# New column split for the last down projection, final norm and stores; the second weight block's high/low split moved from GpSimd to ScalarE and VectorE at start-up

A Trainium2 kernel in raw Bass, reviewed for correctness before it was run.

## The reference

~~~python
import math
import jax
import jax.numpy as jnp
from jax import lax
import numpy as np
D_MODEL = 1024
BATCH = 1
SEQ = 1024
DEPTH = 2
DEC_BATCH = 8
DEC_SEQ = 8
PAST_LEN = 8192
PAGE_SIZE = 128
N_EVEN = (DEPTH + 1) // 2
N_ODD = DEPTH // 2
RET_HEADS = 4
RET_DK = D_MODEL // 16
RET_DV = D_MODEL // 8
RET_KEY = RET_HEADS * RET_DK
RET_VALUE = RET_HEADS * RET_DV
RET_CHUNK = 128
ROPE_BASE = 10000.0
LRU_WIDTH = D_MODEL // 2
LRU_BLOCKS = 8
LRU_BLOCK = LRU_WIDTH // LRU_BLOCKS
CONV_W = 4
LRU_C = 8.0
GLA_HEADS = 4
GLA_KEY = D_MODEL // 2
GLA_VALUE = D_MODEL
GLA_DK = GLA_KEY // GLA_HEADS
GLA_DV = GLA_VALUE // GLA_HEADS
GLA_RANK = 16
GLA_TAU = 16.0
GLA_CHUNK = 64
D_FF = 4 * D_MODEL
EPS = 1e-6
EVEN_IN = 2 * RET_KEY + 2 * RET_VALUE + 2 * LRU_WIDTH
EVEN_SPLITS = (RET_KEY, 2 * RET_KEY, 2 * RET_KEY + RET_VALUE, 2 * RET_KEY + 2 * RET_VALUE,
               2 * RET_KEY + 2 * RET_VALUE + LRU_WIDTH)
EVEN_MIX = RET_VALUE + LRU_WIDTH
ODD_IN = 2 * GLA_KEY + 2 * GLA_VALUE + GLA_RANK
ODD_SPLITS = (GLA_KEY, 2 * GLA_KEY, 2 * GLA_KEY + GLA_VALUE, 2 * GLA_KEY + 2 * GLA_VALUE)
kernel_name = 'hybrid_retention_rglru_gla_decode_step'
def rmsnorm(x, g):
    xf = x.astype(jnp.float32)
    y = xf * lax.rsqrt(jnp.mean(xf * xf, axis=-1, keepdims=True) + EPS)
    return (y * g.astype(jnp.float32)).astype(x.dtype)
def head_rms(x):
    return x * lax.rsqrt(jnp.mean(x * x, axis=-1, keepdims=True) + EPS)
def rope(x, pos):
    half = x.shape[-1] // 2
    inv = ROPE_BASE ** (-jnp.arange(half, dtype=jnp.float32) / half)
    ang = pos.astype(jnp.float32)[:, None] * inv[None, :]
    cos = jnp.cos(ang)[None, :, None, :]
    sin = jnp.sin(ang)[None, :, None, :]
    x1, x2 = x[..., :half], x[..., half:]
    return jnp.concatenate([x1 * cos - x2 * sin, x1 * sin + x2 * cos], axis=-1)
def retention_chunked(q, k, v, s0):
    B, T, H, _ = q.shape
    C = math.gcd(T, RET_CHUNK)
    n = T // C
    lg = jnp.log1p(-jnp.exp2(-5.0 - jnp.arange(H, dtype=jnp.float32)))
    idx = jnp.arange(C, dtype=jnp.float32)
    rel = idx[:, None] - idx[None, :]
    decay_mask = jnp.where(rel[None] >= 0, jnp.exp(jnp.maximum(rel, 0.0)[None] * lg[:, None, None]), 0.0)
    q_decay = jnp.exp((idx + 1.0)[:, None] * lg[None, :])
    k_decay = jnp.exp((C - 1.0 - idx)[:, None] * lg[None, :])
    chunk_decay = jnp.exp(C * lg)
    def split(a):
        return a.reshape(B, n, C, H, a.shape[-1]).transpose(1, 0, 2, 3, 4)
    def step(s, blk):
        qc, kc, vc = blk
        scores = jnp.einsum('bihd,bjhd->bhij', qc, kc) * decay_mask[None]
        o = (jnp.einsum('bhij,bjhe->bihe', scores, vc)
             + jnp.einsum('bihd,bhde->bihe', qc * q_decay[None, :, :, None], s))
        s = (s * chunk_decay[None, :, None, None]
             + jnp.einsum('bjhd,bjhe->bhde', kc * k_decay[None, :, :, None], vc))
        return s, o
    s, o = lax.scan(step, s0, (split(q), split(k), split(v)))
    return o.transpose(1, 0, 2, 3, 4).reshape(B, T, H, -1), s
def gla_chunked(q, k, v, log_a, s0):
    B, T, H, _ = q.shape
    C = math.gcd(T, GLA_CHUNK)
    n = T // C
    causal = jnp.tril(jnp.ones((C, C), dtype=bool))
    def split(a):
        return a.reshape(B, n, C, H, a.shape[-1]).transpose(1, 0, 2, 3, 4)
    def step(s, blk):
        qc, kc, vc, gc = blk
        b = jnp.cumsum(gc, axis=1)
        diff = b[:, :, None] - b[:, None, :]
        w = jnp.exp(jnp.where(causal[None, :, :, None, None], diff, -jnp.inf))
        scores = jnp.einsum('bihd,bjhd,bijhd->bhij', qc, kc, w)
        o = (jnp.einsum('bhij,bjhe->bihe', scores, vc)
             + jnp.einsum('bihd,bhde->bihe', qc * jnp.exp(b), s))
        b_last = b[:, -1]
        s = (s * jnp.exp(b_last)[..., None]
             + jnp.einsum('bjhd,bjhe->bhde', kc * jnp.exp(b_last[:, None] - b), vc))
        return s, o
    s, o = lax.scan(step, s0, (split(q), split(k), split(v), split(log_a)))
    return o.transpose(1, 0, 2, 3, 4).reshape(B, T, H, -1), s
def causal_conv(x, buf, w, bias):
    T = x.shape[1]
    full = jnp.concatenate([buf, x], axis=1)
    out = bias[None, None, :] + full[:, 0:T] * w[0]
    for i in range(1, CONV_W):
        out = out + full[:, i:i + T] * w[i]
    return out, full[:, -(CONV_W - 1):]
def rg_lru(x, h0, reset, w_a, b_a, w_i, b_i, lam):
    B, T, W = x.shape
    xb = x.reshape(B, T, LRU_BLOCKS, LRU_BLOCK)
    r = jax.nn.sigmoid(jnp.einsum('btnc,ncd->btnd', xb, w_a.astype(jnp.float32)).reshape(B, T, W) + b_a.astype(jnp.float32))
    i = jax.nn.sigmoid(jnp.einsum('btnc,ncd->btnd', xb, w_i.astype(jnp.float32)).reshape(B, T, W) + b_i.astype(jnp.float32))
    log_a = -LRU_C * r * jax.nn.softplus(-lam.astype(jnp.float32))
    a = jnp.exp(log_a)
    mult = jnp.where(reset[None, :, None], 1.0, jnp.sqrt(-jnp.expm1(2.0 * log_a)))
    b = mult * (i * x)
    b = b.at[:, 0].add(a[:, 0] * h0)
    def combine(lhs, rhs):
        a1, b1 = lhs
        a2, b2 = rhs
        return a1 * a2, a2 * b1 + b2
    _, h = lax.associative_scan(combine, (a, b), axis=1)
    return h, h[:, -1]
def even_mixer(h, pos, ret_s, lru_h, conv_buf, w_in, w_out, conv_w, conv_b, w_a, b_a, w_i, b_i, lam):
    B, T, _ = h.shape
    proj = (h @ w_in).astype(jnp.float32)
    q, k, v, g, xr, xg = jnp.split(proj, EVEN_SPLITS, axis=-1)
    q = rope(q.reshape(B, T, RET_HEADS, RET_DK), pos)
    k = rope(k.reshape(B, T, RET_HEADS, RET_DK), pos) * (RET_DK ** -0.5)
    v = v.reshape(B, T, RET_HEADS, RET_DV)
    ret_o, ret_new = retention_chunked(q, k, v, ret_s.astype(jnp.float32))
    ret_out = jax.nn.silu(g) * head_rms(ret_o).reshape(B, T, RET_VALUE)
    xc, conv_new = causal_conv(xr, conv_buf.astype(jnp.float32), conv_w.astype(jnp.float32), conv_b.astype(jnp.float32))
    hr, lru_new = rg_lru(xc, lru_h.astype(jnp.float32), pos == 0, w_a, b_a, w_i, b_i, lam)
    lru_out = hr * jax.nn.gelu(xg)
    mix = jnp.concatenate([ret_out, lru_out], axis=-1).astype(h.dtype) @ w_out
    return mix, ret_new.astype(ret_s.dtype), lru_new.astype(lru_h.dtype), conv_new.astype(conv_buf.dtype)
def odd_mixer(h, gla_s, w_in, w_gate2, b_gate, norm_w, w_out):
    B, T, _ = h.shape
    proj = (h @ w_in).astype(jnp.float32)
    q, k, v, r, glr = jnp.split(proj, ODD_SPLITS, axis=-1)
    q = q.reshape(B, T, GLA_HEADS, GLA_DK) * (GLA_DK ** -0.5)
    k = k.reshape(B, T, GLA_HEADS, GLA_DK)
    v = v.reshape(B, T, GLA_HEADS, GLA_DV)
    gate_logit = glr @ w_gate2.astype(jnp.float32) + b_gate.astype(jnp.float32)
    log_a = (jax.nn.log_sigmoid(gate_logit) / GLA_TAU).reshape(B, T, GLA_HEADS, GLA_DK)
    o, s_new = gla_chunked(q, k, v, log_a, gla_s.astype(jnp.float32))
    o = head_rms(o) * norm_w.astype(jnp.float32)
    mix = (jax.nn.silu(r) * o.reshape(B, T, GLA_VALUE)).astype(h.dtype) @ w_out
    return mix, s_new.astype(gla_s.dtype)
def trunk(x, pos, ret_s, lru_h, conv_buf, gla_s, norm_mix, norm_mlp, norm_final,
          w_in_even, w_out_even, conv_w, conv_b, lru_w_a, lru_b_a, lru_w_i, lru_b_i, lru_lambda,
          w_in_odd, gla_w_gate2, gla_b_gate, gla_norm, w_out_odd, w_up, w_down):
    rets, lrus, convs, glas = [], [], [], []
    for layer in range(DEPTH):
        h = rmsnorm(x, norm_mix[layer])
        if layer % 2 == 0:
            e = layer // 2
            m, rs, lh, cb = even_mixer(h, pos, ret_s[e], lru_h[e], conv_buf[e], w_in_even[e], w_out_even[e],
                                       conv_w[e], conv_b[e], lru_w_a[e], lru_b_a[e], lru_w_i[e], lru_b_i[e],
                                       lru_lambda[e])
            rets.append(rs)
            lrus.append(lh)
            convs.append(cb)
        else:
            o = layer // 2
            m, gs = odd_mixer(h, gla_s[o], w_in_odd[o], gla_w_gate2[o], gla_b_gate[o], gla_norm[o], w_out_odd[o])
            glas.append(gs)
        x = x + m
        h = rmsnorm(x, norm_mlp[layer])
        x = x + jnp.square(jax.nn.relu(h @ w_up[layer])) @ w_down[layer]
    y = rmsnorm(x, norm_final)
    return y, jnp.stack(rets), jnp.stack(lrus), jnp.stack(convs), jnp.stack(glas)
def setup_inputs(seed: int = 0) -> dict:
    key = jax.random.key(seed)
    ks = jax.random.split(key, 28)
    def nrm(k, shape, scale):
        return jax.random.normal(k, shape, jnp.float32) * scale
    radius = jax.random.uniform(ks[20], (N_EVEN, LRU_WIDTH), jnp.float32, 0.9, 0.999)
    return {
        'x_prompt': nrm(ks[0], (BATCH, SEQ, D_MODEL), 1.0),
        'x_sample': nrm(ks[1], (DEC_BATCH, DEC_SEQ, D_MODEL), 1.0),
        'state_ret': nrm(ks[2], (N_EVEN, DEC_BATCH, RET_HEADS, RET_DK, RET_DV), 0.1),
        'state_lru': nrm(ks[3], (N_EVEN, DEC_BATCH, LRU_WIDTH), 0.5),
        'state_conv': nrm(ks[4], (N_EVEN, DEC_BATCH, CONV_W - 1, LRU_WIDTH), 1.0),
        'state_gla': nrm(ks[5], (N_ODD, DEC_BATCH, GLA_HEADS, GLA_DK, GLA_DV), 0.1),
        'norm_mix': 1.0 + nrm(ks[6], (DEPTH, D_MODEL), 0.02),
        'norm_mlp': 1.0 + nrm(ks[7], (DEPTH, D_MODEL), 0.02),
        'norm_final': 1.0 + nrm(ks[8], (D_MODEL,), 0.02),
        'w_in_even': nrm(ks[9], (N_EVEN, D_MODEL, EVEN_IN), D_MODEL ** -0.5),
        'w_out_even': nrm(ks[10], (N_EVEN, EVEN_MIX, D_MODEL), EVEN_MIX ** -0.5),
        'conv_w': nrm(ks[11], (N_EVEN, CONV_W, LRU_WIDTH), CONV_W ** -0.5),
        'conv_b': nrm(ks[12], (N_EVEN, LRU_WIDTH), 0.02),
        'lru_w_a': nrm(ks[13], (N_EVEN, LRU_BLOCKS, LRU_BLOCK, LRU_BLOCK), LRU_BLOCK ** -0.5),
        'lru_b_a': nrm(ks[14], (N_EVEN, LRU_WIDTH), 0.02),
        'lru_w_i': nrm(ks[15], (N_EVEN, LRU_BLOCKS, LRU_BLOCK, LRU_BLOCK), LRU_BLOCK ** -0.5),
        'lru_b_i': nrm(ks[16], (N_EVEN, LRU_WIDTH), 0.02),
        'lru_lambda': jnp.log(radius) - jnp.log1p(-radius),
        'w_in_odd': nrm(ks[17], (N_ODD, D_MODEL, ODD_IN), D_MODEL ** -0.5),
        'gla_w_gate2': nrm(ks[18], (N_ODD, GLA_RANK, GLA_KEY), GLA_RANK ** -0.5),
        'gla_b_gate': nrm(ks[19], (N_ODD, GLA_KEY), 0.02),
        'gla_norm': 1.0 + nrm(ks[21], (N_ODD, GLA_DV), 0.02),
        'w_out_odd': nrm(ks[22], (N_ODD, GLA_VALUE, D_MODEL), GLA_VALUE ** -0.5),
        'w_up': nrm(ks[23], (DEPTH, D_MODEL, D_FF), D_MODEL ** -0.5),
        'w_down': nrm(ks[24], (DEPTH, D_FF, D_MODEL), 0.5 * D_FF ** -0.5),
    }
def reference(x_prompt, x_sample, state_ret, state_lru, state_conv, state_gla,
              norm_mix, norm_mlp, norm_final, w_in_even, w_out_even, conv_w, conv_b,
              lru_w_a, lru_b_a, lru_w_i, lru_b_i, lru_lambda,
              w_in_odd, gla_w_gate2, gla_b_gate, gla_norm, w_out_odd, w_up, w_down):
    n_p = x_prompt.shape[0]
    dt = x_prompt.dtype
    pos_prompt = jnp.arange(x_prompt.shape[1], dtype=jnp.int32)
    pos_sample = PAST_LEN + jnp.arange(x_sample.shape[1], dtype=jnp.int32)
    ret0 = jnp.zeros((N_EVEN, n_p, RET_HEADS, RET_DK, RET_DV), dt)
    lru0 = jnp.zeros((N_EVEN, n_p, LRU_WIDTH), dt)
    conv0 = jnp.zeros((N_EVEN, n_p, CONV_W - 1, LRU_WIDTH), dt)
    gla0 = jnp.zeros((N_ODD, n_p, GLA_HEADS, GLA_DK, GLA_DV), dt)
    y_prompt, ret_p, lru_p, conv_p, gla_p = trunk(
        x_prompt, pos_prompt, ret0, lru0, conv0, gla0, norm_mix, norm_mlp, norm_final,
        w_in_even, w_out_even, conv_w, conv_b, lru_w_a, lru_b_a, lru_w_i, lru_b_i, lru_lambda,
        w_in_odd, gla_w_gate2, gla_b_gate, gla_norm, w_out_odd, w_up, w_down)
    y_sample, ret_s, lru_s, conv_s, gla_s = trunk(
        x_sample, pos_sample, state_ret, state_lru, state_conv, state_gla, norm_mix, norm_mlp, norm_final,
        w_in_even, w_out_even, conv_w, conv_b, lru_w_a, lru_b_a, lru_w_i, lru_b_i, lru_lambda,
        w_in_odd, gla_w_gate2, gla_b_gate, gla_norm, w_out_odd, w_up, w_down)
    return (y_prompt, y_sample, ret_p, ret_s, lru_p, lru_s, conv_p, conv_s, gla_p, gla_s)
_drawn_inputs = setup_inputs
def setup_inputs(seed=0):
    import zlib
    import numpy as np
    out = dict(_drawn_inputs(seed))
    spreads = {}
    factors = {'norm_mlp': 2.972,
     'norm_final': 2.987,
     'lru_b_a': 8.0,
     'lru_b_i': 7.286,
     'gla_b_gate': 6.762,
     'gla_norm': 6.558}
    for name, (base, spread) in spreads.items():
        noise = np.random.default_rng([zlib.crc32(name.encode()), seed]).standard_normal(out[name].shape)
        drawn = base * np.exp(spread * noise) if base else spread * noise
        out[name] = jnp.asarray(drawn.astype(out[name].dtype))
    for name, factor in factors.items():
        out[name] = (out[name] * factor).astype(out[name].dtype)
    return out
~~~

## The kernel before

This version passed the check below.

Parts that the change does not touch are left out, as marked.

~~~python
from contextlib import ExitStack
import numpy as np
import concourse.bass as bass
from concourse import mybir
ALU = mybir.AluOpType
ACT = mybir.ActivationFunctionType
AX = mybir.AxisListType
F32 = mybir.dt.float32
F32R = mybir.dt.float32r
U32 = mybir.dt.uint32
P = 128
D = 1024
KT = D // P
SEQ = 1024
NS, LS = 8, 8
TS = NS * LS
T = SEQ + TS
PAST = 8192
EPS = 1e-6
GROUPS = [(0, 384), (384, 384), (768, T - 768)]
CH = 128
CHUNKS = [(c * CH, CH) for c in range(SEQ // CH)] + [(SEQ, TS)]
LAST = len(CHUNKS) - 1
RH, RDK, RDV = 4, 64, 128
HALF = RDK // 2
GH, GDK, GDV = 4, 128, 256
LT = 4
LEVELS = 7
SPLIT = 4
SLEVELS = 3
TAU = 16.0
FF = 4 * D
FCH = 4
NFC = FF // (FCH * P)
N_EVEN_IN = 20
N_OUT = 8
N_MLP = 2 * FF // P
N_ODD_IN = 25
B_EVEN_IN = 0
B_EVEN_OUT = B_EVEN_IN + N_EVEN_IN
B_MLP0 = B_EVEN_OUT + N_OUT
B_ODD_IN = B_MLP0 + N_MLP
B_ODD_OUT = B_ODD_IN + N_ODD_IN
B_MLP1 = B_ODD_OUT + N_OUT
N_STEPS = B_MLP1 + N_MLP
MLP_BODY = ([("up", 1, j) for j in range(4)] + [("down", 0, j) for j in range(4)]
            + [("up", 2, j) for j in range(4)] + [("down", 1, j) for j in range(4)])
MLP_HEAD = [("up", 0, j) for j in range(4)]
MLP_TAIL = [("up", 7, j) for j in range(4)] + [("down", 6, j) for j in range(4)] + [("down", 7, j) for j in range(4)]
MLP_TURNS = (NFC - 2) // 2
SECOND = (B_EVEN_IN + 1, B_MLP0 + 1, B_ODD_IN + 1, B_MLP1 + 1)
MS_BANK = (6, 7, 6)
APART = tuple(range(B_EVEN_IN + 9, B_EVEN_IN + 16, 2))
EARLY = (B_EVEN_IN + 2, 0)
# ... lines 55 to 62 left out
C_NORM = 0
C_CW = 40
C_CB = 56
C_BA = 60
C_BI = 64
C_LAM = 68
C_BG = 72
C_GN = 76
N_PRM = 78
A_ID, A_MASK, A_MASKS = 0, 128, 640
A_DQ, A_DQS, A_DK, A_DKS = 896, 1024, 1088, 1216
A_OH, A_GC = 1280, 1288
N_CSA = 1292
G_ID, G_MASK = 0, P
G_MASKS = G_MASK + CH + LEVELS * CH // 2
G_OH = G_MASKS + TS + SLEVELS * TS // 2
G_RS = G_OH + NS
N_CSG = G_RS + TS
N_CST = max(N_CSA, N_CSG)
EORDER = [0, 1, 2, 3, 4, 5, LAST, 6, 7]
NORM_BANK = (3, 4, 5, 7)
# ... lines 84 to 126 left out
UNITS = odd_units()
UNIT_AT = {u: n for n, u in enumerate(UNITS)}
ORDER = [0, 1, 2, 3, 4, 5, 8, 6, 7]
PLACES = [(h, c) for h in range(GH) for c in ORDER]
PAIRS = NS // 2
CU_BANK = (7, 5, 7, 5)
# ... lines 133 to 153 left out
def odd_schedule():
    S = lambda unit: [("S", UNIT_AT[unit], g) for g in range(3)]
# ... lines 156 to 219 left out
def build(nc, xT, ws, prm_in, csa, csg, cs_in, wla, wli, wg2_in, st_ret, st_lru, st_conv, st_gla,
          yT, retp_o, rets_o, lru_o, conv_o, glap_o, glas_o, x_spill):
    ctx = ExitStack()
    with ctx:
        def sb(name, shape, dt=F32):
            return ctx.enter_context(nc.sbuf_tensor(name, shape, dt))
        def freed(name, shape, dt=F32):
            with nc.sbuf_tensor(name, shape, dt) as t:
                return t
        def sem(name):
            return ctx.enter_context(nc.semaphore(name))
        X = sb("X", [P, 8, T])
        RA0 = freed("RA0", [P, 2, 8, T], F32R)
        GA = freed("GA", [P, 16, T])
        RA1 = sb("RA1", [P, 2, 8, T], F32R)
        EB = freed("EB", [P, 16, T])
        RB = sb("RB", [P, 2, 8, T], F32R)
        WR = sb("WR", [P, 2, 1024])
        WH = sb("WH", [P, 2, 1024], F32R)
        WL = sb("WL", [P, 2, 1024], F32R)
        CST = sb("CST", [P, N_CST])
        RS = sb("RS", [P, T])
        LW = freed("LW", [P, 2, 4, P])
        KV = freed("KV", [P, 768])
        MK = freed("MK", [P, 1024])
        TR = sb("TR", [P, T])
        PRM = sb("PRM", [P, N_PRM])
        ONES = sb("ONES", [P, P])
        ZERO = sb("ZERO", [P, 2])
        EPST = sb("EPST", [P, 2])
        N_SMALL = 3456
        EV = freed("EV", [P, N_SMALL])
        OD = sb("OD", [P, N_SMALL])
        SR = EV[:, 0:256].rearrange("p (a d) -> p a d", a=2)
        SC = [EV[:, 256:768], EV[:, 2136:2648]]
        KVT = [KV, EV[:, 1368:2136]]
        KM = [w.rearrange("p (b d) -> p b d", b=2) for w in (EV[0:TS, 2648:3160], EV[0:TS, 768:1280])]
        SM = EV[:, 1024:1368]
        MIXED = [4, 5, 6, 7, 0, 1, 2, 3]
        PS = ctx.enter_context(nc.psum_tensor("PS", [P, 8, 512], F32))
        SQT = TR[:, :]
        CO = SM[:, 0:108].rearrange("p (f s w) -> p f s w", f=4, s=9)
        LO = SM[:, 108:144].rearrange("p (f s) -> p f s", f=4)
        H0 = SM[:, 144:176].rearrange("p (f s) -> p f s", f=4)
        CV = SM[:, 176:272].rearrange("p (f s w) -> p f s w", f=4, s=8)
        LV = SM[:, 272:336].rearrange("p (v f) -> p v f", f=4)
        TM = SM[:, 336:344]
# ... lines 267 to 298 left out
        d_ready, x_ready, lev_ready = sem("d_ready"), sem("x_ready"), sem("lev_ready")
        gkv_turned, gkv_copied, gsc_done, gsc_masked = sem("gkv_turned"), sem("gkv_copied"), sem("gsc_done"), sem("gsc_masked")
        gu_done, gs_updated, go_done, go_copied = sem("gu_done"), sem("gs_updated"), sem("go_done"), sem("go_copied")
        gn_sq, gn_ms, gn_log, gn_rs, gn_done = sem("gn_sq"), sem("gn_ms"), sem("gn_log"), sem("gn_rs"), sem("gn_done")
        r_silu = sem("r_silu")
        gmix_done = sem("gmix_done")
        y_ready = sem("y_ready")
        def prm(c):
            return PRM[:, c:c + 1]
        def grp(g):
            s, n = GROUPS[g]
            return slice(s, s + n)
        def bank_free(n, g, o, two, after_two):
            if two and o == 1:
                return 6 * n + g + 1
            if second(n - 1) or apart(n) or apart(n - 1):
                return 6 * n - 12 + 2 * (g + 1)
            return 6 * n - 6 + (4 + g if after_two else 2 * (g + 1))
        def bank(n, g):
            if early(n, g):
                return 7
            return 3 + g if second(n) or apart(n) else g
        even = even_schedule()
        odd = odd_schedule()
        RST = [EB[:, 2 + a, 0:NS * P].rearrange("p (b d) -> p b d", b=NS) for a in range(2)]
        KN = EB[:, 14:16, :]
        NB = EB[:, 0:2, :].rearrange("p a t -> p (a t)")[:, 0:RH * 384].rearrange("p (h n) -> p h n", h=RH)
# ... lines 326 to 330 left out
        GLR = GA[:, 6, :]
# ... lines 332 to 342 left out
        GDEC = OD[:, 2944:2960]
        gRT = [OD[:, 2560:2944], OD[:, 3072:3456]]
        rounded = RA1[:, :, :, :].rearrange("p a t n -> p (a t n)")[0:96, 7 * T + at[0]:]
        GLH, WGH = rounded[:, 0:T], rounded[:, T:T + GH * GDK]
# ... lines 347 to 354 left out
        RING = [3 * t + g for t in range(8) for g in range(3) if (t, g) not in ((6, 2), (7, 2))]
# ... lines 356 to 392 left out
        N_AHEAD = sum(i[0] == "L" for i in odd[:odd.index(("B", 0, 0))])
# ... lines 394 to 403 left out
        def _(sp):
            def load(n, slot):
                sp.dma_start(WR[:, slot, :], ws[bass.ts(n, P), :]).then_inc(w_loaded[slot], 16)
            load(0, 0)
            sp.wait_ge(x_loaded[4], 16)
            load(1, 1)
            sp.wait_ge(x_loaded[KT - 1], 16)
            sp.dma_start(CST[:, 0:N_CSA], csa).then_inc(csa_loaded, 16)
            sp.dma_start(H0, st_lru).then_inc(small_loaded, 16)
            sp.dma_start(CV, st_conv).then_inc(small_loaded, 16)
            sp.wait_ge(lw_zero, 1)
            for w, src in enumerate((wla, wli)):
                for half in range(2):
                    sp.dma_start(LW[64 * half:64 * (half + 1), w, :, 64 * half:64 * (half + 1)],
                                 src[half]).then_inc(lw_loaded, 16)
            with sp.Fori(1, N_STEPS // 2) as i:
                for slot in range(2):
                    sp.wait_ge(w_split, 2 * i + slot - 1)
                    load(2 * i + slot, slot)
            sp.wait_ge(w_split, N_STEPS - 2)
            load(N_STEPS - 1, 0)
            for g in range(3):
                for k in range(KT):
                    sp.wait_ge(y_ready, KT * g + k + 1)
                    sp.dma_start(yT[k, :, grp(g)], X[:, k, grp(g)]).then_inc(stored, 16)
            sp.wait_ge(stored, 16 * (3 * KT + 3))
            sp.wait_ge(x_spilled, 16)
            sp.wait_ge(rs_stored, 32)
            sp.wait_ge(gp_stored, 16 * GH)
            sp.wait_ge(gsb_stored, 16 * GH)
        @block.gpsimd
        def _(pool):
            def parts(n, half, slot, first):
                pool.wait_ge(w_loaded[slot], 16 * half + 16)
                if not first:
                    pool.wait_ge(gemm_done, 6 * n - 6)
                nc.gpsimd.tensor_tensor(WH[:, slot, :], WR[:, slot, :], ZERO[:, 0:1].to_broadcast([P, 1024]),
                                        ALU.add).then_inc(w_high, 1)
                pool.wait_ge(w_high, n + 1)
                nc.gpsimd.tensor_tensor(WL[:, slot, :], WR[:, slot, :], WH[:, slot, :].bitcast(F32),
                                        ALU.subtract).then_inc(w_split, 1)
            nc.gpsimd.memset(ZERO[:, :], 0.0).then_inc(zero_set, 1)
            pool.wait_ge(zero_set, 1)
            parts(0, 0, 0, True)
            parts(1, 0, 1, True)
            with pool.Fori(1, (N_STEPS - 4) // 2) as i:
                for slot in range(2):
                    parts(2 * i + slot, i, slot, False)
            parts(N_STEPS - 5, (N_STEPS - 5) // 2, 0, False)
            pool.wait_ge(gemm_done, 6 * (B_MLP1 + 56))
            for j in range(4):
                n = N_STEPS - 4 + j
                pool.wait_ge(w_loaded[n % 2], 16 * (n // 2) + 16)
                nc.gpsimd.tensor_tensor(RB[:, 0, j, 0:1024], WR[:, n % 2, :], ZERO[:, 0:1].to_broadcast([P, 1024]),
                                        ALU.add).then_inc(w_high, 1)
                pool.wait_ge(w_high, n + 1)
                nc.gpsimd.tensor_tensor(RB[:, 1, j, 0:1024], WR[:, n % 2, :], RB[:, 0, j, 0:1024].bitcast(F32),
                                        ALU.subtract).then_inc(w_split, 1)
        @block.tensor
        def _(pe):
            def mm(out, lhsT, rhs, start, stop):
                return nc.tensor.matmul(out, lhsT, rhs, start=start, stop=stop, skip_group_check=True)
            def group(n, slot, g, src, tiles, w0, o=0, two=False, after_two=False, signal=2, part=None):
                if g == 0 and o == 0 and part != 1:
                    pe.wait_ge(w_split, n + 1)
                if apart(n) and n == APART[0] and part != 1:
                    pe.wait_ge(gates_read, 6 * LT)
# ... lines 471 to 481 left out
                if part != 0:
                    last.then_inc(gemm_done, signal)
            def step(n, slot, src, after_two=False, norm=None):
                for g in range(3):
                    group(n, slot, g, src, range(KT), 0, after_two=after_two)
                    if g == 0 and norm is not None:
                        rms_end(norm)
            def first_step(n, src, f, norm=None, after_two=False, order=range(KT), between=None):
                slot = n % 2
                pe.wait_ge(w_split, n + 1)
                for at, k in enumerate(order):
                    if at == 2 and between is not None:
                        between()
                    pe.wait_ge(h_low, 8 * f + at + 1)
                    for g, (s, size) in enumerate(GROUPS):
                        if at == 0 and n:
                            pe.wait_ge(psum_free, bank_free(n, g, 0, False, after_two))
                        out = PS[:, g, 0:size]
                        wh, wl = WH[:, slot, k * P:(k + 1) * P], WL[:, slot, k * P:(k + 1) * P]
# ... lines 501 to 508 left out
            def rms_group(g, r):
                s, size = GROUPS[g]
                nc.tensor.matmul(PS[:, ms_bank(r, g), 0:size], ONES[:, :], RS[:, s:s + size],
                                 start=True, stop=True).then_inc(ms_done, 1)
            def rms(r):
                pe.wait_ge(consts_set, 2)
                pe.wait_ge(square_used, 7 * (r + 1))
                rms_group(0, r)
                if r:
                    rms_group(1, r)
            def rms_end(r):
                pe.wait_ge(rs_log, 3 * r + (1 if r else 2))
                rms_group(2, r)
            def mlp(n0, layer, parts_of, norm):
                def one(kind, c, j, n, slot, alow, after_two, parts_of=None, norm=None):
                    if kind == "up":
                        if parts_of is not None:
# ... lines 526 to 535 left out
                for m, (kind, c, j) in enumerate(MLP_HEAD):
                    one(kind, c, j, n0 + m, (n0 + m) % 2, 0, False, parts_of if m == 0 else None,
                        norm if m < 2 else None)
                with pe.Fori(0, MLP_TURNS) as i:
                    for m, (kind, c, j) in enumerate(MLP_BODY):
                        one(kind, c, j, 16 * i + (n0 + 4 + m), (n0 + m) % 2, 24 * i + (96 * layer + 12 * (c + 1)),
                            kind == "up" and j == 0)
                for m, (kind, c, j) in enumerate(MLP_TAIL if layer == 0 else MLP_TAIL[:8]):
                    one(kind, c, j, n0 + 52 + m, (n0 + m) % 2, 96 * layer + 12 * (c + 1),
                        (kind == "up" and j == 0) or m == 8)
            def last_down(n0):
                pe.wait_ge(a_low, 96 + 96)
                for g, (s, size) in enumerate(GROUPS):
                    for m in range(KT):
                        q = KT * g + m
                        if g == 0 and m % 2 == 0:
                            pe.wait_ge(w_split, n0 + 60 + m // 2 + 1)
                        if q < 3:
                            pe.wait_ge(psum_free, 6 * (n0 + 60) - 2 + q)
                        elif q >= 7:
                            pe.wait_ge(psum_free, 6 * (n0 + 60) + q - 6)
                        out = PS[:, q % 7, 0:size]
                        for k in range(FCH):
                            at = (4 * (m % 2) + k) * P
                            wh, wl = RB[:, 0, m // 2, at:at + P], RB[:, 1, m // 2, at:at + P]
                            hi, lo = RA1[:, 0, 4 + k, s:s + size], RA1[:, 1, 4 + k, s:s + size]
                            mm(out, wh, hi, k == 0, False)
                            mm(out, wh, lo, False, False)
                            last = mm(out, wl, hi, False, k == FCH - 1)
                        last.then_inc(gemm_done, 1)
                        if g and m == 1:
                            last_rms(g - 1)
                last_rms(2)
            def last_rms(g):
                s, size = GROUPS[g]
                pe.wait_ge(square_used, 7 * 4 + 7 * (g + 1))
                if g:
                    pe.wait_ge(rs_log, 3 * 4 + g)
                nc.tensor.matmul(PS[:, 7, 0:size], ONES[:, :], RS[:, s:s + size],
                                 start=True, stop=True).then_inc(ms_done, 1)
            def head_sum(item):
                g, h = item[1:]
                size = GROUPS[g][1]
                if h == 0:
                    pe.wait_ge(rn_sq, g + 1)
                    pe.wait_ge(kv_copied, 2 * before("RA", item))
                if h == 2:
# ... lines 583 to 585 left out
                nc.tensor.matmul(PS[:, NORM_BANK[h], 0:size], ONES[:, :], NB[:, h, 0:size],
                                 start=True, stop=True).then_inc(rn_ms, 1)
            ident = CST[:, A_ID:A_ID + P]
            for item in even:
                kind = item[0]
                if kind in "GS":
# ... lines 592 to 594 left out
                    else:
# ... lines 596 to 599 left out
                        for g in (range(3) if kind == "G" else [item[2]]):
                            if (u, g) == (1, 2):
                                group(u, u % 2, g, RA0, range(4), 0, part=0)
                                pe.wait_ge(rs_log, 1)
                                rms_group(1, 0)
                                group(u, u % 2, g, RA0, range(4, KT), 4, part=1)
# ... lines 606 to 610 left out
                elif kind == "GATE":
# ... lines 612 to 614 left out
                    for g, (s, size) in enumerate(GROUPS):
                        if f == 0 and g == 0:
                            pe.wait_ge(psum_free, 6 * 2 + 2)
                            pe.wait_ge(rs_log, 3)
                        for w in range(2):
                            q = 2 * (3 * f + g) + w
                            if q > 4:
                                pe.wait_ge(gates_read, q - 4)
                            nc.tensor.matmul(PS[:, 3 + q % 5, 0:size], LW[:, w, f, :], EB[:, 12 + f, s:s + size],
                                             start=True, stop=True).then_inc(gates_done, 1)
                elif kind == "RA":
                    c = item[1]
# ... lines 627 to 735 left out
            for item in odd:
# ... lines 737 to 789 left out
                elif kind == "B":
# ... lines 791 to 818 left out
                    if ahead("L", *item):
                        pe.wait_ge(lg_read, ahead("L", *item))
                    mm(PS[:, 7, 0:256], kvt[:, 0:128], kvt[:, 128:384], True, True).then_inc(gu_done, 1)
                elif kind == "CO":
                    h, i = item[1:]
# ... lines 824 to 847 left out
                elif kind == "GNM":
                    h, g = item[1:]
                    size = GROUPS[g][1]
                    if (h, g) != (GH - 1, 2):
                        pe.wait_ge(gn_sum, 3 * h + g + 1)
                        pe.wait_ge(gs_updated, update(h, LAST, PAIRS - 2) + 1 if g == 1 else updates_before(item))
                        nc.tensor.matmul(PS[:, 7, 0:size], ONES[:, :], gSQ[:, 0:size], start=True, stop=True).then_inc(gn_ms, 1)
            def last_head_sum():
                pe.wait_ge(gn_sq, 3 * GH)
# ... lines 857 to 869 left out
        def _(act):
# ... lines 871 to 875 left out
            A = nc.scalar.activation
            def high(f, k, dst, gain):
                scale = 1.0 if gain is None else prm(C_NORM + 8 * gain + k)
                A(dst[:, 0, k, :], X[:, k, :], ACT.Copy, scale=scale).then_inc(h_high, 1)
            def square(r, k, SQ):
                if k > 1:
                    act.wait_ge(square_used, 7 * r + k - 1)
                A(RS[:, :] if k == 0 else SQ, X[:, k, :], ACT.Square).then_inc(square_ready, 1)
            def rstd(r):
                act.wait_ge(consts_set, 2)
                for g, (s, size) in enumerate(GROUPS):
                    act.wait_ge(ms_done, 3 * r + g + 1)
                    A(RS[:, s:s + size], PS[:, ms_bank(r, g), 0:size], ACT.Ln, bias=EPST[:, 0:1], scale=1.0 / D).then_inc(rs_log, 1)
                act.wait_ge(rs_log, 3 * (r + 1))
                for g in range(3):
                    A(RS[:, grp(g)], RS[:, grp(g)], ACT.Exp, scale=-0.5).then_inc(rs_ready, 1)
            def outputs(n0, f, gain, norm):
                for k in range(KT):
# ... lines 894 to 897 left out
            def mlp(n0, layer, f, gain, norm):
                def one(n, v, tile):
                    for g, (s, size) in enumerate(GROUPS):
                        act.wait_ge(psum_free, 6 * n + 2 * (g + 1))
                        A(TR[:, grp(g)], TR[:, grp(g)], ACT.Square).then_inc(sq_done, 1)
                        act.wait_ge(sq_done, v + (g + 1))
                        A(RA1[:, 0, tile, s:s + size], TR[:, grp(g)], ACT.Copy).then_inc(a_high, 1)
                v0 = 96 * layer
                for m, (kind, c, j) in enumerate(MLP_HEAD):
# ... lines 907 to 912 left out
                    if kind == "up":
                        one(n0 + 52 + m, v0 + 12 * c + 3 * j, 4 * (c % 2) + j)
                if f is None:
                    return
                for k in range(KT):
                    act.wait_ge(psum_free, 6 * (n0 + N_MLP - 4) + 3 * (k + 1))
                    high(f, k, RB, gain)
                    if k == 0:
                        act.wait_ge(a_low, v0 + 96)
                    square(norm, k, SQT)
                rstd(norm)
            def last_squares(n0, g, ms):
                s, size = GROUPS[g]
                for m in ms:
                    act.wait_ge(psum_free, 6 * (n0 + 60) + KT * g + m + 1)
                    if g == 0 and m == 0:
                        act.wait_ge(a_low, 96 + 96)
                    if m > 2:
                        act.wait_ge(square_used, 7 * 4 + 7 * g + m - 2)
                    elif m and g:
                        act.wait_ge(square_used, 7 * 4 + 7 * g)
                    dst = RS[:, grp(g)] if m == 0 else TR[:, 384 * (m % 2):384 * (m % 2) + size]
                    A(dst, X[:, m, grp(g)], ACT.Square).then_inc(square_ready, 1)
            def last_rstd(g):
                s, size = GROUPS[g]
                act.wait_ge(ms_done, 3 * 4 + g + 1)
                A(RS[:, grp(g)], PS[:, 7, 0:size], ACT.Ln, bias=EPST[:, 0:1], scale=1.0 / D).then_inc(rs_log, 1)
                act.wait_ge(rs_log, 3 * 4 + g + 1)
                A(RS[:, grp(g)], RS[:, grp(g)], ACT.Exp, scale=-0.5).then_inc(rs_ready, 1)
            def last_norm(n0):
                last_squares(n0, 0, range(KT))
                for g in (1, 2):
                    last_squares(n0, g, range(3))
                    last_rstd(g - 1)
                    last_squares(n0, g, range(3, KT))
                nc.scalar.preload_act_table(ACT.Ln)
                last_rstd(2)
            act.dma_start(PRM[:, :], prm_in).then_inc(prm_loaded, 16)
            for k in range(KT):
                act.dma_start(X[:, k, :], xT[k]).then_inc(x_loaded[k], 16)
            act.wait_ge(prm_loaded, 16)
            nc.scalar.preload_act_table(ACT.Ln)
            def first_square(k):
                A(RS[:, :] if k == 0 else EB[:, 8 + k, :], X[:, k, :], ACT.Square).then_inc(square_ready, 1)
            for k in range(KT):
                act.wait_ge(x_loaded[k], 16)
                high(0, k, RA0, 0)
            for k in range(KT):
                first_square(k)
            rstd(0)
            link(A(LV[:, 0, :], PRM[:, C_LAM:C_LAM + LT], ACT.Abs))
            link(A(LV[:, 1, :], LV[:, 0, :], ACT.Exp, scale=-1.0))
            A(LV[:, 2, :], LV[:, 1, :], ACT.Ln, bias=EPST[:, 1:2]).then_inc(lam_act, 1)
            for item in even:
                kind = item[0]
                if kind == "GATE":
                    f = item[1]
                    for g, (s, size) in enumerate(GROUPS):
                        for w in range(2):
                            q = 2 * (3 * f + g) + w
                            act.wait_ge(gates_done, q + 1)
                            A(EB[:, 4 + 4 * w + f, s:s + size], PS[:, 3 + q % 5, 0:size], ACT.Sigmoid,
                              bias=prm((C_BA, C_BI)[w] + f)).then_inc(gates_read, 1)
                elif kind == "L1":
                    f = item[1]
# ... lines 978 to 980 left out
                    link(A(X[:, f, :], EB[:, 4 + f, :], ACT.Tanh, scale=LV[:, 8, f:f + 1]))
                    A(EB[:, 4 + f, :], EB[:, 4 + f, :], ACT.Exp, scale=LV[:, 9, f:f + 1]).then_inc(l1_act, 1)
                elif kind == "L2":
                    f = item[1]
# ... lines 985 to 988 left out
                    if f == LT - 1:
                        act.wait_ge(l2_done, LT)
                        act.dma_start(EB[:, 12:14, :], cs_in).then_inc(cs_loaded, 16)
                        act.dma_start(lru_o, LO).then_inc(stored, 16)
                        act.dma_start(conv_o, CO).then_inc(stored, 16)
                elif kind == "DECAY":
                    act.wait_ge(decay_done, 1)
# ... lines 996 to 1011 left out
                elif kind == "RA":
# ... lines 1013 to 1021 left out
                    A(kv[0:n, 0:256].rearrange("p (h a i) -> p a h i", h=RH, a=2),
                      PS[0:n, 3, 0:256].rearrange("p (a h i) -> p a h i", h=RH, a=2), ACT.Copy).then_inc(kv_copied, 1)
                    act.wait_ge(kv_turned, 2 * k + 2)
                    A(kv[0:n, 256:768], PS[0:n, 4, :], ACT.Copy).then_inc(kv_copied, 1)
                elif (kind == "RB" and item[1] < LAST) or item == ("RCO", PAIRS - 1):
                    c = item[1] if kind == "RB" else LAST
                    k = EORDER.index(c)
                    s, n = CHUNKS[c]
                    act.wait_ge(o_done, k + 1)
                    A(X[:, 0:4, s:s + n], PS[:, 6, 0:RH * n].rearrange("p (h t) -> p h t", h=RH), ACT.Copy).then_inc(o_copied, 1)
                    if c == 6:
                        act.wait_ge(s_updated, state(6))
                        for a in range(2):
                            act.dma_start(rets_o[a], EB[:, 2 + a, 0:NS * P]).then_inc(rs_stored, 16)
                elif kind == "RN1":
# ... lines 1037 to 1040 left out
                    if g:
                        act.wait_ge(rn_done, g)
                    A(NB[:, :, 0:size], X[:, 0:4, s:s + size], ACT.Square).then_inc(rn_sq, 1)
                elif kind == "RNM":
                    g, h = item[1:]
                    size = GROUPS[g][1]
                    act.wait_ge(rn_ms, RH * g + h + 1)
                    A(NB[:, h, 0:size], PS[:, NORM_BANK[h], 0:size], ACT.Ln, bias=EPST[:, 0:1],
                      scale=1.0 / RDV).then_inc(rn_log, 1)
                elif kind == "RN2":
                    g = item[1]
                    act.wait_ge(rn_log, RH * (g + 1))
                    A(NB, NB, ACT.Exp, scale=-0.5).then_inc(rn_rs, 1)
                elif kind == "RH":
                    if item[1] == 4:
                        act.wait_ge(gemm_done, 6 * B_EVEN_OUT)
                    high(1, item[1], RA1, None)
                elif kind == "RL":
                    h = item[1]
                    act.wait_ge(gated, RH + h + 1)
                    A(RA1[:, 0, h, 0:768], X[:, h, 0:768], ACT.Copy).then_inc(early_high, 1)
                elif kind == "RES":
                    act.wait_ge(kv_turned, 2 * len(EORDER))
                    for m in range(4):
                        act.dma_start(EB[:, 4 + m, :], xT[m]).then_inc(xr_loaded[m], 16)
                    act.wait_ge(s_updated, 2 * PAIRS + 8)
                    act.dma_start(retp_o, SR[:, :, :].rearrange("p a d -> p (a d)")).then_inc(stored, 16)
                elif kind == "RT":
                    act.wait_ge(rn_log, RH * 3)
# ... lines 1070 to 1199 left out
        def _(dve):
            V = nc.vector
# ... lines 1202 to 1207 left out
            def link(ins):
                step(ins)
                settle()
            def low(f, k, dst, gain, at=None):
                dve.wait_ge(h_high, 8 * f + (k if at is None else at) + 1)
                hi = dst[:, 0, k, :].bitcast(F32)
                if gain is None:
                    V.tensor_tensor(dst[:, 1, k, :], X[:, k, :], hi, ALU.subtract).then_inc(h_low, 1)
                else:
                    V.scalar_tensor_tensor(dst[:, 1, k, :], X[:, k, :], prm(C_NORM + 8 * gain + k), hi,
                                           ALU.mult, ALU.subtract).then_inc(h_low, 1)
            def add_square(r, k, SQ):
                if k == 0:
                    return
                dve.wait_ge(square_ready, 8 * r + k + 1)
                if k > 1:
                    dve.wait_ge(square_used, 7 * r + k - 1)
                V.tensor_tensor(RS[:, :], RS[:, :], SQ, ALU.add).then_inc(square_used, 1)
            def project(n, g, dst, norm):
                s, size = GROUPS[g]
                dve.wait_ge(rs_ready, 3 * norm + g + 1)
                dve.wait_ge(gemm_done, 6 * n + 2 * (g + 1))
                V.tensor_tensor(dst, PS[:, bank(n, g), 0:size], RS[:, s:s + size], ALU.mult).then_inc(psum_free, 2)
            def outputs(n0, turn, f, gain, norm, at):
                for m in range(N_OUT):
# ... lines 1233 to 1242 left out
            def mlp(n0, layer, f, gain, norm):
                def up(n, v, tile, first):
                    for g, (s, size) in enumerate(GROUPS):
                        if first:
                            dve.wait_ge(rs_ready, 3 * (norm - 1) + g + 1)
                        dve.wait_ge(gemm_done, 6 * n + 2 * (g + 1))
                        if not (first and layer == 0):
# ... lines 1250 to 1252 left out
                    for g, (s, size) in enumerate(GROUPS):
                        dve.wait_ge(a_high, v + g + 1)
                        V.tensor_tensor(RA1[:, 1, tile, s:s + size], TR[:, grp(g)],
                                        RA1[:, 0, tile, s:s + size].bitcast(F32), ALU.subtract).then_inc(a_low, 1)
                def down(n, j, last=False):
                    for o in range(2):
                        for g, (s, size) in enumerate(GROUPS):
# ... lines 1260 to 1276 left out
                        else:
                            down(n, j)
                for m, (kind, c, j) in enumerate(MLP_TAIL if f is not None else MLP_TAIL[:8]):
                    n = n0 + 52 + m
                    if kind == "up":
                        up(n, v0 + 12 * c + 3 * j, 4 * (c % 2) + j, False)
                    else:
                        down(n, j, c == NFC - 1)
                if f is not None:
                    low(f, KT - 1, RB, gain)
                    add_square(norm, KT - 1, SQT)
            def last_add(g, m):
                s, size = GROUPS[g]
                dve.wait_ge(square_ready, 8 * 4 + KT * g + m + 1)
                if m > 1:
                    dve.wait_ge(square_used, 7 * 4 + 7 * g + m - 1)
                V.tensor_tensor(RS[:, grp(g)], RS[:, grp(g)], TR[:, 384 * (m % 2):384 * (m % 2) + size],
                                ALU.add).then_inc(square_used, 1)
            def scale_out(g, k):
                dve.wait_ge(rs_ready, 3 * 4 + g + 1)
                V.scalar_tensor_tensor(X[:, k, grp(g)], X[:, k, grp(g)], prm(C_NORM + 32 + k), RS[:, grp(g)],
                                       ALU.mult, ALU.mult).then_inc(y_ready, 1)
            def last_down(n0):
                for g, (s, size) in enumerate(GROUPS):
                    for m in range(KT):
                        q = KT * g + m
                        dve.wait_ge(gemm_done, 6 * (n0 + 60) + q + 1)
                        if q == 0:
                            dve.wait_ge(psum_free, 6 * (n0 + 60))
                        V.tensor_tensor(X[:, m, grp(g)], PS[:, q % 7, 0:size], X[:, m, grp(g)],
                                        ALU.add).then_inc(psum_free, 1)
                        if m > 1:
                            last_add(g, m - 1)
                        if g and 3 <= m < 7:
                            scale_out(g - 1, 2 * (m - 3))
                            scale_out(g - 1, 2 * (m - 3) + 1)
                    last_add(g, KT - 1)
                for k in range(KT):
                    scale_out(2, k)
            V.memset(LW[:, :, :, :], 0.0).then_inc(lw_zero, 1)
            V.memset(ONES[:, :], 1.0).then_inc(consts_set, 1)
            V.memset(EPST[:, 0:1], EPS).then_inc(consts_set, 1)
            V.memset(EPST[:, 1:2], 1.0).then_inc(consts_set, 1)
            def first_add(k):
                dve.wait_ge(square_ready, k + 1)
                if k > 1:
                    dve.wait_ge(square_used, k - 1)
                V.tensor_tensor(RS[:, :], RS[:, :], EB[:, 8 + k, :], ALU.add).then_inc(square_used, 1)
            for k in range(KT):
                low(0, k, RA0, 0)
            for k in range(1, KT):
                first_add(k)
            def decay_rates():
                dve.wait_ge(lam_act, 1)
                lam, e, logw = PRM[:, C_LAM:C_LAM + LT], LV[:, 1, :], LV[:, 2, :]
                link(V.tensor_scalar(LV[:, 3, :], e, 1.0, None, ALU.add))
                link(V.tensor_scalar(LV[:, 3, :], LV[:, 3, :], -1.0, None, ALU.add))
                link(V.tensor_scalar(LV[:, 4, :], LV[:, 3, :], 0.0, None, ALU.is_equal))
                link(V.tensor_tensor(LV[:, 3, :], LV[:, 3, :], LV[:, 4, :], ALU.add))
                link(V.reciprocal(LV[:, 5, :], LV[:, 3, :]))
                link(V.tensor_tensor(LV[:, 6, :], logw, e, ALU.mult))
                link(V.tensor_tensor(LV[:, 6, :], LV[:, 6, :], LV[:, 5, :], ALU.mult))
                link(V.tensor_tensor(LV[:, 4, :], LV[:, 4, :], e, ALU.mult))
# ... lines 1340 to 1372 left out
            for item in even:
# ... lines 1374 to 1384 left out
                elif kind == "CONV":
                    f = item[1]
                    x, xc = X[:, f, :], EB[:, 12 + f, :]
                    dve.wait_ge(psum_free, 6 * (f + 1))
                    dve.wait_ge(square_used, 7)
                    dve.wait_ge(small_loaded, 32)
                    tap = lambda i: prm(C_CW + 4 * f + i)
# ... lines 1392 to 1734 left out
def constants():
    f32 = np.float32
    pos = np.concatenate([np.arange(SEQ), np.tile(PAST + np.arange(LS), NS)]).astype(f32)
    inv = (10000.0 ** (-np.arange(HALF) / HALF)).astype(f32)
    ang = (pos[None, :] * inv[:, None]).astype(f32).astype(np.float64)
    cs = np.stack([np.tile(np.cos(ang), (RH, 1)), np.tile(np.sin(ang), (RH, 1))], 1).astype(f32)
# ... lines 1741 to 1804 left out
def kernel(**inputs):
# ... lines 1806 to 1834 left out
    args = [nc.dram_tensor(k, v.shape, F32, kind="ExternalInput").ap() for k, v in arrays.items()]
    args += [nc.dram_tensor(k, s, F32, kind="ExternalOutput").ap() for k, s in outs.items()]
    args.append(nc.dram_tensor("x_spill", (P, KT, T), F32, kind="Internal").ap())
# ... lines 1838 to 1849 left out
~~~

## The change

The tail of the kernel (last down projection, final RMS norm, output stores) now uses the column groups 416/416/256 instead of 384/384/320. The piece left after the last matmul is therefore smaller, and some output scaling is deferred past the last square sum. At the start, ScalarE rounds weight block 1 into `WH` and VectorE forms the remainder in `WL`, so the first GEMMs need not wait for GpSimd to split two blocks in a row. GpSimd resumes with blocks 2 and 3 once the first square sum is done, then runs its loop from `i = 2`.

~~~diff
--- before.py
+++ after.py
@@ -17,8 +17,9 @@
 T = SEQ + TS
 PAST = 8192
 EPS = 1e-6
 GROUPS = [(0, 384), (384, 384), (768, T - 768)]
+ENDS = [(0, 416), (416, 416), (832, T - 832)]
 CH = 128
 CHUNKS = [(c * CH, CH) for c in range(SEQ // CH)] + [(SEQ, TS)]
 LAST = len(CHUNKS) - 1
 RH, RDK, RDV = 4, 64, 128
@@ -307,8 +308,11 @@
             return PRM[:, c:c + 1]
         def grp(g):
             s, n = GROUPS[g]
             return slice(s, s + n)
+        def end(g):
+            s, n = ENDS[g]
+            return slice(s, s + n)
         def bank_free(n, g, o, two, after_two):
             if two and o == 1:
                 return 6 * n + g + 1
             if second(n - 1) or apart(n) or apart(n - 1):
@@ -424,9 +428,9 @@
             load(N_STEPS - 1, 0)
             for g in range(3):
                 for k in range(KT):
                     sp.wait_ge(y_ready, KT * g + k + 1)
-                    sp.dma_start(yT[k, :, grp(g)], X[:, k, grp(g)]).then_inc(stored, 16)
+                    sp.dma_start(yT[k, :, end(g)], X[:, k, end(g)]).then_inc(stored, 16)
             sp.wait_ge(stored, 16 * (3 * KT + 3))
             sp.wait_ge(x_spilled, 16)
             sp.wait_ge(rs_stored, 32)
             sp.wait_ge(gp_stored, 16 * GH)
@@ -444,10 +448,12 @@
                                         ALU.subtract).then_inc(w_split, 1)
             nc.gpsimd.memset(ZERO[:, :], 0.0).then_inc(zero_set, 1)
             pool.wait_ge(zero_set, 1)
             parts(0, 0, 0, True)
-            parts(1, 0, 1, True)
-            with pool.Fori(1, (N_STEPS - 4) // 2) as i:
+            pool.wait_ge(square_used, 7)
+            for slot in range(2):
+                parts(2 + slot, 1, slot, False)
+            with pool.Fori(2, (N_STEPS - 4) // 2) as i:
                 for slot in range(2):
                     parts(2 * i + slot, i, slot, False)
             parts(N_STEPS - 5, (N_STEPS - 5) // 2, 0, False)
             pool.wait_ge(gemm_done, 6 * (B_MLP1 + 56))
@@ -544,9 +550,9 @@
                     one(kind, c, j, n0 + 52 + m, (n0 + m) % 2, 96 * layer + 12 * (c + 1),
                         (kind == "up" and j == 0) or m == 8)
             def last_down(n0):
                 pe.wait_ge(a_low, 96 + 96)
-                for g, (s, size) in enumerate(GROUPS):
+                for g, (s, size) in enumerate(ENDS):
                     for m in range(KT):
                         q = KT * g + m
                         if g == 0 and m % 2 == 0:
                             pe.wait_ge(w_split, n0 + 60 + m // 2 + 1)
@@ -566,9 +572,9 @@
                         if g and m == 1:
                             last_rms(g - 1)
                 last_rms(2)
             def last_rms(g):
-                s, size = GROUPS[g]
+                s, size = ENDS[g]
                 pe.wait_ge(square_used, 7 * 4 + 7 * (g + 1))
                 if g:
                     pe.wait_ge(rs_log, 3 * 4 + g)
                 nc.tensor.matmul(PS[:, 7, 0:size], ONES[:, :], RS[:, s:s + size],
@@ -921,25 +927,25 @@
                         act.wait_ge(a_low, v0 + 96)
                     square(norm, k, SQT)
                 rstd(norm)
             def last_squares(n0, g, ms):
-                s, size = GROUPS[g]
+                s, size = ENDS[g]
                 for m in ms:
                     act.wait_ge(psum_free, 6 * (n0 + 60) + KT * g + m + 1)
                     if g == 0 and m == 0:
                         act.wait_ge(a_low, 96 + 96)
                     if m > 2:
                         act.wait_ge(square_used, 7 * 4 + 7 * g + m - 2)
                     elif m and g:
                         act.wait_ge(square_used, 7 * 4 + 7 * g)
-                    dst = RS[:, grp(g)] if m == 0 else TR[:, 384 * (m % 2):384 * (m % 2) + size]
-                    A(dst, X[:, m, grp(g)], ACT.Square).then_inc(square_ready, 1)
+                    dst = RS[:, end(g)] if m == 0 else TR[:, 416 * (m % 2):416 * (m % 2) + size]
+                    A(dst, X[:, m, end(g)], ACT.Square).then_inc(square_ready, 1)
             def last_rstd(g):
-                s, size = GROUPS[g]
+                s, size = ENDS[g]
                 act.wait_ge(ms_done, 3 * 4 + g + 1)
-                A(RS[:, grp(g)], PS[:, 7, 0:size], ACT.Ln, bias=EPST[:, 0:1], scale=1.0 / D).then_inc(rs_log, 1)
+                A(RS[:, end(g)], PS[:, 7, 0:size], ACT.Ln, bias=EPST[:, 0:1], scale=1.0 / D).then_inc(rs_log, 1)
                 act.wait_ge(rs_log, 3 * 4 + g + 1)
-                A(RS[:, grp(g)], RS[:, grp(g)], ACT.Exp, scale=-0.5).then_inc(rs_ready, 1)
+                A(RS[:, end(g)], RS[:, end(g)], ACT.Exp, scale=-0.5).then_inc(rs_ready, 1)
             def last_norm(n0):
                 last_squares(n0, 0, range(KT))
                 for g in (1, 2):
                     last_squares(n0, g, range(3))
@@ -956,8 +962,10 @@
                 A(RS[:, :] if k == 0 else EB[:, 8 + k, :], X[:, k, :], ACT.Square).then_inc(square_ready, 1)
             for k in range(KT):
                 act.wait_ge(x_loaded[k], 16)
                 high(0, k, RA0, 0)
+            act.wait_ge(w_loaded[1], 16)
+            A(WH[:, 1, :], WR[:, 1, :], ACT.Copy).then_inc(w_high, 1)
             for k in range(KT):
                 first_square(k)
             rstd(0)
             link(A(LV[:, 0, :], PRM[:, C_LAM:C_LAM + LT], ACT.Abs))
@@ -1285,33 +1293,36 @@
                 if f is not None:
                     low(f, KT - 1, RB, gain)
                     add_square(norm, KT - 1, SQT)
             def last_add(g, m):
-                s, size = GROUPS[g]
+                s, size = ENDS[g]
                 dve.wait_ge(square_ready, 8 * 4 + KT * g + m + 1)
                 if m > 1:
                     dve.wait_ge(square_used, 7 * 4 + 7 * g + m - 1)
-                V.tensor_tensor(RS[:, grp(g)], RS[:, grp(g)], TR[:, 384 * (m % 2):384 * (m % 2) + size],
+                V.tensor_tensor(RS[:, end(g)], RS[:, end(g)], TR[:, 416 * (m % 2):416 * (m % 2) + size],
                                 ALU.add).then_inc(square_used, 1)
             def scale_out(g, k):
                 dve.wait_ge(rs_ready, 3 * 4 + g + 1)
-                V.scalar_tensor_tensor(X[:, k, grp(g)], X[:, k, grp(g)], prm(C_NORM + 32 + k), RS[:, grp(g)],
+                V.scalar_tensor_tensor(X[:, k, end(g)], X[:, k, end(g)], prm(C_NORM + 32 + k), RS[:, end(g)],
                                        ALU.mult, ALU.mult).then_inc(y_ready, 1)
+            OUT_AT = [(0, 0, 0, 0, 0), (0, 2, 4, 6, 8), (0, 2, 4, 5, 5)]
             def last_down(n0):
-                for g, (s, size) in enumerate(GROUPS):
+                for g, (s, size) in enumerate(ENDS):
                     for m in range(KT):
                         q = KT * g + m
                         dve.wait_ge(gemm_done, 6 * (n0 + 60) + q + 1)
                         if q == 0:
                             dve.wait_ge(psum_free, 6 * (n0 + 60))
-                        V.tensor_tensor(X[:, m, grp(g)], PS[:, q % 7, 0:size], X[:, m, grp(g)],
+                        V.tensor_tensor(X[:, m, end(g)], PS[:, q % 7, 0:size], X[:, m, end(g)],
                                         ALU.add).then_inc(psum_free, 1)
                         if m > 1:
                             last_add(g, m - 1)
                         if g and 3 <= m < 7:
-                            scale_out(g - 1, 2 * (m - 3))
-                            scale_out(g - 1, 2 * (m - 3) + 1)
+                            for k in range(*OUT_AT[g][m - 3:m - 1]):
+                                scale_out(g - 1, k)
                     last_add(g, KT - 1)
+                    for k in range(OUT_AT[g][4], KT if g else 0):
+                        scale_out(g - 1, k)
                 for k in range(KT):
                     scale_out(2, k)
             V.memset(LW[:, :, :, :], 0.0).then_inc(lw_zero, 1)
             V.memset(ONES[:, :], 1.0).then_inc(consts_set, 1)
@@ -1323,8 +1334,11 @@
                     dve.wait_ge(square_used, k - 1)
                 V.tensor_tensor(RS[:, :], RS[:, :], EB[:, 8 + k, :], ALU.add).then_inc(square_used, 1)
             for k in range(KT):
                 low(0, k, RA0, 0)
+            dve.wait_ge(w_split, 1)
+            dve.wait_ge(w_high, 2)
+            V.tensor_tensor(WL[:, 1, :], WR[:, 1, :], WH[:, 1, :].bitcast(F32), ALU.subtract).then_inc(w_split, 1)
             for k in range(1, KT):
                 first_add(k)
             def decay_rates():
                 dve.wait_ge(lam_act, 1)
~~~

## The check

The check is the build for the chip, then a run in the instruction-level simulator with its race detector on. The run must end, and the outputs must be finite and agree with the reference within bounds. The ways it can end:

A. it passes
B. a data race: two accesses to the same memory (SBUF, PSUM or DRAM) that nothing orders, a PSUM bank conflict among them
C. a semaphore race: a wait that different increments can meet, or an increment or clear that is not ordered with a wait and can change what the wait sees
D. deadlock or hang: instructions wait on each other for ever, whether the build finds the cycle, the simulator stops, or the run times out
E. NaN or inf turns up in an output or on the way
F. wrong values: finite, but they differ from the reference by more than the check allows
G. a read of memory that was never written or still holds another tile's data, or an access out of bounds
H. the build refuses the kernel: no space, an operand or instruction that the hardware rules do not allow, or a check of the builder such as low-precision accumulation
I. the chip stops the program with an error

## The review, before the run

**Weight split at the start (highest risk).** `w_high` and `w_split` used to be raised by GpSimd alone, and now each has two producers.

*`w_split`.*
- VectorE executes `dve.wait_ge(w_split, 1)` before its own increment, so its increment is always the second.
- GpSimd's third increment follows `pool.wait_ge(square_used, 7)`. VectorE reaches 7 only in `first_add`, which comes after its `WL[:, 1, :]` instruction, and each add also waits on the one before.
- The waits for 1 and 2 in PE and SP therefore each have one possible meaning.

*`w_high`.*
- GpSimd raises it after `WH[:, 0, :]`, then waits `pool.wait_ge(w_high, n + 1)`, which is 1 for n = 0. Only then does it read `WH[:, 0, :]`.
- ScalarE raises the same semaphore after `A(WH[:, 1, :], WR[:, 1, :], ACT.Copy)`. Before that it has waited only on `prm_loaded`, `x_loaded[k]` and `w_loaded[1]`.
- `load(1, 1)` on SP waits on `x_loaded[4]`. Nothing in that chain depends on GpSimd.
- So the wait for 1 can be met by GpSimd's own increment or by ScalarE's. If ScalarE's lands first, GpSimd may start the subtract while `WH[:, 0, :]` is still being written.
- In a normal run GpSimd is microseconds ahead, so values would come out right, but no line orders the two.
- An `act.wait_ge(w_high, 1)` before the copy would close it. A separate semaphore would also do.
- VectorE's `dve.wait_ge(w_high, 2)` needs both increments and is sound. GpSimd's wait for 3 comes after `square_used` 7, so it is sound too.

**Buffers in the split.**
- `load(3, 1)` waits for `w_split` 2. VectorE has then read `WR[:, 1, :]`, and ScalarE's read precedes that through `w_high`.
- `parts(3, 1, 1, False)` overwrites `WH`/`WL` slot 1 after `gemm_done` 12, so steps 0 and 1 are finished.
- Totals still match: 188 GpSimd increments plus one elsewhere give `N_STEPS` = 189 on each semaphore.
- The peeled pair 2, 3 and `Fori(2, 92)` cover the same blocks as before.
- No cycle arises: VectorE's path to `square_used` 7 needs ScalarE, the loads and block 0, and never PE.

**ENDS coverage and banks.**
- 416 + 416 + 256 = 1088 = `T`, and each group fits a 512-column fp32 PSUM bank.
- The `q % 7` rotation and the `psum_free` waits do not depend on size, and bank 7 stays guarded by `rs_log`.
- PE waits for `a_low` 192 before reading `RA1`, so the moved boundaries cross no unfinished group.
- VectorE waits `psum_free` 6*(n0+60) at q = 0, which completes all earlier `X` updates made on the old groups.

**RS and TR.**
- ScalarE's first `RS` write waits for `a_low` 192, after every up projection has read `RS`.
- The `TR` halves are 0:416 and 416:832, disjoint and inside 1088 columns.
- Reuse for m > 2 waits for the add two steps earlier. For m = 1, 2 with g > 0 it waits for the whole previous group.

**OUT_AT.**
- For g = 1 the slices give k ranges 0–2, 2–4, 4–6, 6–8 and nothing afterwards.
- For g = 2 they give 0–2, 2–4, 4–5, an empty range, then 5–8 after the last add.
- For g = 0 the tail range is `range(0, 0)`. The final loop scales group 2.
- That is 24 `y_ready` increments in the g, k order SP expects.
- `scale_out(0, …)` at g = 1, m = 3 needs `last_rstd(0)`. That needs PE past m = 1 and ScalarE past m = 2, both reachable.

**Numerics and dtypes.** ScalarE's Copy into an F32R tensor is already used for `RA0`. The remainder is computed from the rounded value, so high plus low still represents the weight. Both VectorE inputs start at partition 0.

The place that deserves the least trust is the shared `w_high` count between GpSimd's wait for 1 and ScalarE's unordered increment.

A 27%, B 7%, C 59%, D 2%, E 1%, F 2%, G 1%, H 1%, I 0%

Forecast: C

## The result

The version failed with a semaphore race.

~~~text
SemaphoreRace: Activation (I-12003) increments semaphore 103:w_high from 1 to 2 and is not ordered after Pool (I-155)'s wait for it >= 1, which can be met by Pool (I-153) (incremented it to 1) and also by this update: on hardware the wait may pass after either.
~~~

## The repair

A later version passed the same check. Against the failing version:

~~~diff
--- before.py
+++ after.py
@@ -957,18 +957,19 @@
             for k in range(KT):
                 act.dma_start(X[:, k, :], xT[k]).then_inc(x_loaded[k], 16)
             act.wait_ge(prm_loaded, 16)
             nc.scalar.preload_act_table(ACT.Ln)
             def first_square(k):
                 A(RS[:, :] if k == 0 else EB[:, 8 + k, :], X[:, k, :], ACT.Square).then_inc(square_ready, 1)
             for k in range(KT):
                 act.wait_ge(x_loaded[k], 16)
                 high(0, k, RA0, 0)
+            act.wait_ge(w_split, 1)
             act.wait_ge(w_loaded[1], 16)
             A(WH[:, 1, :], WR[:, 1, :], ACT.Copy).then_inc(w_high, 1)
             for k in range(KT):
                 first_square(k)
             rstd(0)
             link(A(LV[:, 0, :], PRM[:, C_LAM:C_LAM + LT], ACT.Abs))
             link(A(LV[:, 1, :], LV[:, 0, :], ACT.Exp, scale=-1.0))
             A(LV[:, 2, :], LV[:, 1, :], ACT.Ln, bias=EPST[:, 1:2]).then_inc(lam_act, 1)
             for item in even:
~~~

## Why

**The fault.** Before the change every shown increment of `w_high` came from GpSimd, so the count followed one engine's own order. The change adds a second producer on ScalarE:

`A(WH[:, 1, :], WR[:, 1, :], ACT.Copy).then_inc(w_high, 1)`

GpSimd's `parts(0, 0, 0, True)` still writes `WH[:, 0, :]`, raises `w_high`, and then executes `pool.wait_ge(w_high, n + 1)` with n = 0. That is a wait for 1, placed before the subtract that reads `WH[:, 0, :]`.

Before its copy ScalarE has waited for `prm_loaded`, all eight `x_loaded[k]` and `w_loaded[1]`. SP's `load(1, 1)` waits only for `x_loaded[4]`. Nothing in this chain depends on GpSimd.

In the simulated run GpSimd came first: Pool (I-153) raised the count to 1, and ScalarE (I-12003) raised it from 1 to 2. In the other order ScalarE's increment alone would make the count 1. GpSimd's wait (I-155) would then pass without its own write having completed. A count says how many increments arrived, not whose. The tool reports this: the wait can be met by either update, and ScalarE's is not ordered after the wait.

**The repair.** One added line removes the fault: `act.wait_ge(w_split, 1)` before the copy. The first `w_split` increment can only be GpSimd's:

- VectorE's increment needs `w_high` at 2, hence ScalarE's copy, which now stands behind this wait.
- GpSimd's increment sits on the subtract, which comes after its wait for `w_high` 1.

ScalarE's increment is therefore ordered after the wait and also after the subtract that the wait protects. This cures the race and does not merely silence the check.

It adds no cycle, because block 0 on GpSimd waits only for `w_loaded[0]` and for GpSimd's own `zero_set` and first `w_high` increments. The price is that ScalarE cannot pass GpSimd's split of block 0. VectorE's own `dve.wait_ge(w_split, 1)` becomes implied by `w_high` 2, and stays harmless.

**Unrelated lines.** `ENDS`, `end(g)`, the 416-column `TR` halves, `OUT_AT` and the peeled loop on GpSimd are untouched by the repair, and that version passed.

**Not settled.** The weaker fix, `act.wait_ge(w_high, 1)` before the copy, was not run. It makes GpSimd's increment come first, so by the code ScalarE's could no longer meet the wait for 1 in its place. It does not put ScalarE's increment after GpSimd's wait, the order whose absence the tool text names.

The passing version does contain that shape on `w_split`. VectorE raises it to 2 after waiting for 1, while SP's wait for 1, at i = 1 and slot 0, is ordered with it by nothing shown. This suggests the checker would accept the weaker fix.

## On a chip

The wait could pass early on a chip if ScalarE's copy finished first, and GpSimd could then start its subtract before its write of `WH[:, 0, :]` had signalled completion; the code shows no order that forbids this. Whether wrong bytes would be read is not settled: the Trainium skill's "GPSIMD Engine Reference" says that each core serves its own 16 partitions and begins the next instruction when its share is done, and of `WH` each core's share of this subtract reads only partitions that the same core wrote. No chip run is shown.

## The review in hindsight

The review named both the fault and the letter. The deciding step was to list what ScalarE had waited for before its increment, and to conclude: "So the wait for 1 can be met by GpSimd's own increment or by ScalarE's." It did not let the likely order excuse the missing one.

Its contrast with `w_split` also held. There VectorE waits for 1 before raising the count to 2, and the passing version keeps that arrangement.

One point was looser, and one was not tested. "In a normal run GpSimd is microseconds ahead" gives a size that nothing shown measures; the tool shows only that GpSimd's increment came first. The proposed `act.wait_ge(w_high, 1)` before the copy would make GpSimd's increment the first, by the same argument that clears `w_split`; it was not run, and the repair that passed used `w_split` instead.

## What to carry to other kernels

When work moves from one engine to another and keeps its semaphore, list every wait on that semaphore, the old producer's waits on itself included. For each, ask which increments could make up the count. For each lower wait, check that the new producer's increment is ordered behind the wait itself, as the repair does, or behind the increments that the wait is meant to count, as VectorE's on `w_split` is. That the simulated order is the intended one proves nothing: here the increments arrived as 1 and then 2, and the race was still real.
